# A change to a kernel

A Trainium2 kernel in Tile for eight cores. Each change is traced through the code before it is run; then its result is given, and at the end why.

## The inputs

From the reference program:

~~~python
D_MODEL = 1024
BATCH = 1
SEQ = 512
DEPTH = 2
GRID_W = 64
MEM_LEN = 256
EPS = 1e-6
NA_HEADS = 8
NA_HEAD_DIM = 64
NA_WIN_H_MAX = 8
NA_WIN_W = 16
NA_WIDTH = NA_HEADS * NA_HEAD_DIM
MLA_HEADS = 8
MLA_Q_RANK = 384
MLA_KV_RANK = 256
MLA_NOPE = 64
MLA_ROPE = 32
MLA_V = 64
MLA_QK = MLA_NOPE + MLA_ROPE
MLA_WIDTH = MLA_HEADS * MLA_V
MLA_Q_BLOCK = 128
ROPE_BASE = 10000.0
ROPE_AXIS_FREQS = MLA_ROPE // 4
MIX_WIDTH = NA_WIDTH + MLA_WIDTH
IN_COLS = 3 * NA_WIDTH + MLA_Q_RANK + MLA_KV_RANK + MLA_ROPE
MEM_HEADS = 4
MEM_HEAD_DIM = 128
MEM_WIDTH = MEM_HEADS * MEM_HEAD_DIM
D_FF = 2816
CONV_W = 3
kernel_name = "hybrid_natten_mla_memory_convffn_encoder"
_drawn_inputs = setup_float32
def setup_float32(seed: int = 0) -> dict:
    key = jax.random.key(0)
    ks = iter(jax.random.split(key, 32))
    L = DEPTH
    return {
        "x": jax.random.normal(next(ks), (BATCH, SEQ, D_MODEL), jnp.float32),
        "mem": jax.random.normal(next(ks), (BATCH, MEM_LEN, D_MODEL), jnp.float32),
        "mix_norm_g": _g(next(ks), (L, D_MODEL)),
        "w_in": _w(next(ks), (L, D_MODEL, IN_COLS), D_MODEL),
        "na_q_g": _g(next(ks), (L, NA_HEAD_DIM)),
        "na_k_g": _g(next(ks), (L, NA_HEAD_DIM)),
        "na_rpb": 0.02 * jax.random.normal(next(ks), (L, NA_HEADS, 2 * NA_WIN_H_MAX - 1, 2 * NA_WIN_W - 1), jnp.float32),
        "q_lat_g": _g(next(ks), (L, MLA_Q_RANK)),
        "kv_lat_g": _g(next(ks), (L, MLA_KV_RANK)),
        "w_uq": _w(next(ks), (L, MLA_Q_RANK, MLA_HEADS * MLA_QK), MLA_Q_RANK),
        "w_ukv": _w(next(ks), (L, MLA_KV_RANK, MLA_HEADS * (MLA_NOPE + MLA_V)), MLA_KV_RANK),
        "mla_q_g": _g(next(ks), (L, MLA_QK)),
        "mla_k_g": _g(next(ks), (L, MLA_QK)),
        "grp_out_g": _g(next(ks), (L, MIX_WIDTH)),
        "w_out": _w(next(ks), (L, MIX_WIDTH, D_MODEL), MIX_WIDTH),
        "mem_norm_g": _g(next(ks), (L, D_MODEL)),
        "mem_tok_norm_g": _g(next(ks), (L, D_MODEL)),
        "mem_w_q": _w(next(ks), (L, D_MODEL, MEM_WIDTH), D_MODEL),
        "mem_w_kv": _w(next(ks), (L, D_MODEL, 2 * MEM_WIDTH), D_MODEL),
        "mem_q_g": _g(next(ks), (L, MEM_HEAD_DIM)),
        "mem_k_g": _g(next(ks), (L, MEM_HEAD_DIM)),
        "mem_w_o": _w(next(ks), (L, MEM_WIDTH, D_MODEL), MEM_WIDTH),
        "ffn_norm_g": _g(next(ks), (L, D_MODEL)),
        "ffn_w_up": _w(next(ks), (L, D_MODEL, 2 * D_FF), D_MODEL),
        "ffn_conv_w": _w(next(ks), (L, CONV_W, 2 * D_FF), CONV_W),
        "ffn_conv_b": 0.02 * jax.random.normal(next(ks), (L, 2 * D_FF), jnp.float32),
        "ffn_w_down": _w(next(ks), (L, D_FF, D_MODEL), D_FF),
    }
def setup_float32(seed=0):
    import zlib
    import numpy as np
    out = dict(_drawn_inputs(seed))
    spreads = {}
    factors = {'na_q_g': 5.543,
     'na_k_g': 4.835,
     'na_rpb': 5.629,
     'q_lat_g': 5.516,
     'kv_lat_g': 2.904,
     'mla_q_g': 5.724,
     'mla_k_g': 5.662,
     'mem_norm_g': 8.0,
     'mem_tok_norm_g': 8.0,
     'mem_q_g': 8.0,
     'mem_k_g': 8.0,
     'ffn_norm_g': 3.941,
     'ffn_conv_b': 3.518}
    for name, (base, spread) in spreads.items():
        noise = np.random.default_rng([zlib.crc32(name.encode()), seed]).standard_normal(out[name].shape)
        drawn = base * np.exp(spread * noise) if base else spread * noise
        out[name] = __import__('jax').numpy.asarray(drawn.astype(out[name].dtype))
    for name, factor in factors.items():
        out[name] = (out[name] * factor).astype(out[name].dtype)
    return out
def setup_inputs():
    return {k: jnp.asarray(v).astype(jnp.bfloat16) for k, v in setup_float32(0).items()}
~~~

## The kernel

This version passes the check below. Parts that the changes do not touch are left out, as marked.

~~~python
import ml_dtypes
import numpy as np
from concourse import bass, mybir
BF = mybir.dt.bfloat16
F16 = mybir.dt.float16
F32 = mybir.dt.float32
F32R = mybir.dt.float32r
ACTF = mybir.ActivationFunctionType
OP = mybir.AluOpType
AX = mybir.AxisListType
GROUPS = [list(range(8))]
EPS = 1e-6
# ... lines 13 to 16 left out
def _consts():
# ... lines 18 to 22 left out
    cs = np.ones((128, 512), np.float32)
# ... lines 24 to 45 left out
    mats = np.concatenate([ident, anti, ones, blk, o96, dup, swp], 1)
    oh = np.zeros((8, 16, 128), np.float32)
    for c in range(16):
        for r_ in range(8):
            oh[r_, c, c * 8 + r_] = 1
    masks = np.zeros((128, 3, 32, 8), np.float32)
    for qp in range(128):
        cq = 15 - qp // 8
        for var, base in enumerate((16, 0, 48)):
            ca = base + cq
            lo = min(max(ca - 8, 0), 48)
            for ck in range(32):
                ka = base - 8 + ck
                if not (lo <= ka < lo + 16):
                    masks[qp, var, ck] = NEG
    return cs, mats, masks.reshape(128, 768), oh.reshape(8, 2048)
class K:
    pass
def kernel(tc, ins, outs):
    nc = tc.nc
    out = outs[0]
# ... lines 67 to 77 stand in the diff
    tt = nc.vector.tensor_tensor
    stt = nc.vector.scalar_tensor_tensor
    ts = nc.vector.tensor_scalar
    with (
        tc.sbuf_pool(name="cst", bufs=1) as cst,
        tc.sbuf_pool(name="wts", bufs=1) as wts,
        tc.sbuf_pool(name="w16", bufs=3) as w16,
        tc.sbuf_pool(name="w1", bufs=1) as w1,
        tc.sbuf_pool(name="b8", bufs=2) as b8,
        tc.sbuf_pool(name="b4", bufs=2) as b4,
        tc.sbuf_pool(name="t2", bufs=4) as t2,
        tc.sbuf_pool(name="fa", bufs=6) as fa,
        tc.sbuf_pool(name="ha", bufs=6) as ha,
        tc.sbuf_pool(name="sm", bufs=4) as sm,
        tc.sbuf_pool(name="xp", bufs=2) as xp,
        tc.psum_pool(name="ps", bufs=8) as pp,
    ):
        def ps(name):
# ... lines 96 to 122 stand in the diff
        for l in range(2):
            pd = nc.dram_tensor(f"rpbpad{l}", [1, 512], BF)
            gp(out=pd[:], in_=zpad[:])
            gp(out=pd[0:1, PAD:PAD + 465], in_=ins["na_rpb"][l].rearrange("h a b -> h (a b)"))
            tp_ = ha.tile([8, 288], BF, name=f"TP{l}", tag="h")
            gp(out=tp_[:, 0:264], in_=bass.AP(pd, PAD - 8, [[31, 8], [1, 264]]))
# ... lines 129 to 145 stand in the diff
            gp(out=GS[56 + 8 * l:64 + 8 * l, 0:64], in_=ins["grp_out_g"][l, 0:512].rearrange("(k p) -> k p", p=64))
# ... lines 147 to 153 stand in the diff
        m16 = cst.tile([128, 3, 128], F16, name="m16")
        nc.vector.tensor_copy(m16[:], mats[:, 0:3, :])
        ident16, anti16, ones16 = m16[:, 0, :], m16[:, 1, :], m16[:, 2, :]
        mr = cst.tile([128, 3, 128], F32R, name="mr")
        nc.vector.tensor_copy(mr[:], mats[:, 2:5, :])
        onesR, blkR, o96R = mr[:, 0, :], mr[:, 1, :], mr[:, 2, :]
        xps = pp.tile([128, 8, 64], BF, name="xps", tag="ps")
        for k in range(8):
# ... lines 162 to 200 stand in the diff
                bp = pp.tile([128, 8, 32], F32, name="bp", tag="ps")
                for c in range(16):
                    src = TP[l][:, c:c + 248].rearrange("j (r e) -> j r e", e=31)
                    win = bass.AP(src.tensor, src.offset, [src.ap[0], (31, 8), (1, 32)])
                    mm(bp[:], oh[:, c, :], win, start=c == 0, stop=c == 15)
                bm = cst.tile([128, 3, 32, 8], F16, name=f"BM{l}")
                for v in range(3):
                    tt(bm[:, v], bp[:].rearrange("p r c -> p c r"), masks[:, v], OP.add)
                BM.append(bm)
        def load_weights(l):
# ... lines 211 to 254 stand in the diff
            M.tok = b4.tile([128, 2, 1024], BF, name="memtok", tag="b4")
            nc.sync.dma_start(out=M.tok[:], in_=ins["mem"][0].rearrange("(b p) d -> p b d", p=128))
            M.w = wts.tile([128, 8, 2, 128], BF, name="memw", tag="wmo")
            src = ins["mem_w_kv"].rearrange("l (k p) (h n) -> l p k h n", p=128, h=2)
            for h in range(2):
                nc.sync.dma_start(
                    out=M.w[:, :, h, :],
                    in_=src[bass.ds(pid // 4, 1), :, :, h, bass.ds((pid % 4) * 128, 128)].rearrange("l p k n -> (l p) k n"))
        epsc = cst.tile([128, 1], F32, name="epsc")
        nc.vector.memset(epsc[:], EPS)
        def nparts(o):
            return 0
        def rstd(o, i):
            n = o.shape[0]
            base = nparts(o)
            act(o, i, ACTF.Ln, bias=epsc[base:base + n, :])
            act(o, o, ACTF.Exp, scale=-0.5)
        def hilo(dst_hi, dst_lo, src):
            act(dst_hi, src, ACTF.Copy)
            if dst_lo is not None:
                tt(dst_lo, src, dst_hi, OP.subtract)
        def xnorm(xT, grow, lo, nm):
            sq = fa.tile([128, 8, 64], F32R, name="sq" + nm, tag="f")
            act(sq[:], xT[:], ACTF.Square, scale=1.0 / 32.0)
            st = ps("st" + nm)
            for k in range(8):
                mm(st[:, 0:64], onesR, sq[:, k, :], start=k == 0, stop=k == 7)
# ... lines 282 to 288 stand in the diff
                tt(hi[:], xg[:], rb, OP.mult)
                return [hi]
            tt(xg[:], xg[:], rb, OP.mult)
            lot = ha.tile([128, 8, 64], F16, name="lo" + nm, tag="h")
            hilo(hi[:], lot[:], xg[:])
            return [hi, lot]
        def mem_kv():
            mT = b8.tile([128, 8, 256], F32, name="mT", tag="b8")
            for kk in range(2):
# ... lines 298 to 304 stand in the diff
            st = ps("mst")
            for k in range(8):
                mm(st[:, 0:256], onesR, sq[:, k, :], start=k == 0, stop=k == 7)
            r = fa.tile([128, 256], F32, name="mr_", tag="f")
            rstd(r[:], st[:, 0:256])
            tt(mT[:], mT[:], GB[:, 48:56].unsqueeze(2).to_broadcast([128, 8, 256]), OP.mult)
            tt(mT[:], mT[:], r[:].unsqueeze(1).to_broadcast([128, 8, 256]), OP.mult)
            hi = b4.tile([128, 8, 256], F16, name="mhi", tag="b4")
            lo = b4.tile([128, 8, 256], F16, name="mlo", tag="b4")
            hilo(hi[:], lo[:], mT[:])
            snd = t2.tile([128, 768], F16, name="msnd", tag="t2")
            kp = ps("mkp")
            for k in range(8):
                for i, h in enumerate((hi, lo)):
                    mm(kp[:, 0:256], M.w[:, k, 0, :], h[:, k, :], start=k == 0 and i == 0, stop=k == 7 and i == 1)
            sk = fa.tile([128, 256], F32R, name="msk", tag="f")
            act(sk[:], kp[:, 0:256], ACTF.Square, scale=128 ** -0.5)
            st2 = ps("mst2")
            mm(st2[:, 0:256], onesR, sk[:], start=True, stop=True)
            rk = fa.tile([128, 256], F32, name="mrk", tag="f")
            rstd(rk[:], st2[:, 0:256])
            kf = fa.tile([128, 256], F32, name="mkf", tag="f")
            tt(kf[:], kp[:, 0:256], rk[:], OP.mult)
            hilo(snd[:, 0:256], snd[:, 256:512], kf[:])
            vp = ps("mvp")
            for b in range(2):
                for k in range(8):
                    for i, h in enumerate((hi, lo)):
                        mm(vp[:, b * 128:(b + 1) * 128], h[:, k, b * 128:(b + 1) * 128], M.w[:, k, 1, :], start=k == 0 and i == 0, stop=k == 7 and i == 1)
            nc.vector.tensor_copy(snd[:, 512:768], vp[:, 0:256])
            M.kv = w1.tile([128, 8, 768], F16, name="memkv")
            bcast([(M.kv[:], snd[:], dict(repeat="R p f -> S p R f"))])
        def bcast(items):
            with tc.collective(replica_groups=GROUPS, shared_outs=[o for o, _, _ in items], sems=len(items)) as cc:
                incs = [cc.remote_dma_broadcast_einops(o, i, remote_sem=s, **kw) for (o, i, kw), s in zip(items, cc.sems)]
                for (o, _, _), n, s in zip(items, incs, cc.sems):
                    cc.wait_inc(s, n, acquire=[o])
        def residual(xT, p, nm):
            xn = xp.tile([128, 8, 64], F32, name="xT" + nm, tag="xT")
            tt(xn[:], xT[:], p[:].rearrange("p (k t) -> p k t", k=8), OP.add)
            return xn
        def layer(l, xT, W):
            HL = l == 0
            npart = 2 if HL else 1
# ... lines 349 to 360 left out
            for k in range(8):
                for hh in h:
                    mm(krp[64:128, 0:64], W.lat[:, k, 640:704], hh[:, k, :], start=n == 0, stop=n == 8 * npart - 1)
                    n += 1
            lsq = fa.tile([128, 5, 64], F32R, name="lsq", tag="f")
            act(lsq[:, 0:3, :], lps[:, 0:192].rearrange("p (m t) -> p m t", m=3), ACTF.Square, scale=384 ** -0.5)
            act(lsq[:, 3:5, :], lps[:, 192:320].rearrange("p (m t) -> p m t", m=2), ACTF.Square, scale=1.0 / 16.0)
            lst = ps("lst")
            for mchunk in range(3):
                mm(lst[:, 0:64], onesR, lsq[:, mchunk, :], start=mchunk == 0, stop=mchunk == 2)
            for mchunk in range(3, 5):
                mm(lst[:, 64:128], onesR, lsq[:, mchunk, :], start=mchunk == 3, stop=mchunk == 4)
            lr = sm.tile([128, 2, 64], F32, name="lr", tag="s")
            rstd(lr[:], lst[:, 0:128].rearrange("p (a t) -> p a t", a=2))
            lat32 = fa.tile([128, 5, 64], F32, name="lat32", tag="f")
            for mchunk in range(5):
                gcol = 72 + 3 * l + mchunk if mchunk < 3 else 78 + 2 * l + mchunk - 3
                stt(lat32[:, mchunk, :], lps[:, mchunk * 64:(mchunk + 1) * 64], GA[:, gcol:gcol + 1], lr[:, 0 if mchunk < 3 else 1, :], OP.mult, OP.mult)
            lat = [ha.tile([128, 5, 64], F16, name="lath", tag="h")]
# ... lines 380 to 392 stand in the diff
            zst = ps("zst")
# ... lines 394 to 407 stand in the diff
                for k in range(8):
                    for hh in h:
                        mm(vps[64 * g:64 * g + 64, 0:256], hh[:, k, :], W.v[:, k, g * 256:(g + 1) * 256], start=n == 0, stop=n == 8 * npart - 1)
                        n += 1
            sv = w1.tile([64, 2, 8, npart, 64], F16, name="sv" + t, tag="sv")
            def vout(p, which):
                for g in range(2):
                    src = p[64 * g:64 * g + 64, 0:256].rearrange("p (h d) -> p h d", h=4)
                    act(sv[:, which, 4 * g:4 * g + 4, 0, :], src, ACTF.Copy)
                    if HL:
                        tt(sv[:, which, 4 * g:4 * g + 4, 1, :], src, sv[:, which, 4 * g:4 * g + 4, 0, :], OP.subtract)
            vout(vps, 0)
            qp = ps("qp")
            for hd in range(8):
# ... lines 422 to 428 stand in the diff
                n = 0
                for k in range(2):
                    for la in lat:
                        mm(kp[0:64, hd * 64:(hd + 1) * 64], W.ukv[:, k, hd, 0:64], la[:, 3 + k, :], start=n == 0, stop=n == 2 * npart - 1)
                        n += 1
            vlp = ps("vlp")
            for g in range(2):
                n = 0
                for k in range(2):
                    for la in lat:
                        mm(vlp[64 * g:64 * g + 64, 0:256], la[:, 3 + k, :], W.ukv[:, k, 4 * g:4 * g + 4, 64:128], start=n == 0, stop=n == 2 * npart - 1)
                        n += 1
            vout(vlp, 1)
            qsq = fa.tile([128, 512], F32R, name="qsq", tag="f")
            act(qsq[:], qp[:], ACTF.Square, scale=96 ** -0.5)
            ksq = fa.tile([128, 8, 64], F32R, name="ksq", tag="f")
            act(ksq[0:64], kp[0:64, :].rearrange("p (h t) -> p h t", h=8), ACTF.Square, scale=96 ** -0.5)
            act(ksq[64:128], krp[64:128, 0:64].unsqueeze(1).to_broadcast([64, 8, 64]), ACTF.Square, scale=96 ** -0.5)
            qst = ps("qst")
            mm(qst[:], o96R, qsq[:], start=True, stop=True)
# ... lines 449 to 458 left out
            sml = b4.tile([128, 8, 2 * npart, 64], F16, name="sml" + t, tag="b4")
            q32 = fa.tile([128, 8, 64], F32, name="q32", tag="f")
            tt(q32[:], qp[:].rearrange("p (h t) -> p h t", h=8), Tq[l][:].unsqueeze(1).to_broadcast([128, 8, 64]), OP.mult)
            k32 = fa.tile([128, 8, 64], F32, name="k32", tag="f")
            kd = k32 if HL else None
            kq_ = k32[:] if HL else sml[:, :, 1, :]
            tt(kq_[0:64], kp[0:64, :].rearrange("p (h t) -> p h t", h=8), kr[0:64], OP.mult)
            tt(kq_[64:128], krr[64:128, 0:64].unsqueeze(1).to_broadcast([64, 8, 64]), kr[64:128], OP.mult)
            if HL:
                tt(q32[:], q32[:], qr[:].rearrange("p (h t) -> p h t", h=8), OP.mult)
                hilo(sml[:, :, 0, :], sml[:, :, 1, :], q32[:])
                hilo(sml[:, :, 2, :], sml[:, :, 3, :], k32[:])
            else:
                tt(sml[:, :, 0, :], q32[:], qr[:].rearrange("p (h t) -> p h t", h=8), OP.mult)
            rml = b4.tile([128, 2 * npart, 8, 64], F16, name="rml" + t, tag="b4")
            vna = w1.tile([64, npart, 8, 128], F16, name="vna" + t, tag="vna")
            nc.gpsimd.memset(vna[:, 0, :, 64:128], 1.0)
            vml = w1.tile([128, npart, 4, 128], F16, name="vml" + t, tag="vml")
            nc.gpsimd.memset(vml[:, 0, :, 0:64], 1.0)
# ... lines 478 to 492 stand in the diff
                nk = (s1 - s0 + 1) * 64
                var, off = ((1, 8) if b == 0 else (2, 0) if b == 3 else (0, 0))
                sp = ps("sna_")
                pairs = [(0, 0), (1, 0), (0, 1)] if HL else [(0, 0)]
                mm(sp[:, 0:nk], anti16, BM[l][:, var, off:off + nk // 8, :], start=True, stop=False)
                for i, (qa, ka) in enumerate(pairs):
                    mm(sp[:, 0:nk], qna[:, qa, 2 * b:2 * b + 2, :].rearrange("p r t -> p (r t)"), kna[:, ka, s0:s1 + 1, :], start=False, stop=i == len(pairs) - 1)
                nm_ = sm.tile([128, 1], F32, name="nmx", tag="s")
                nc.vector.tensor_reduce(nm_[:], sp[:, 0:nk], AX.X, OP.max, negate=True)
                P = ha.tile([128, 256], F16, name="Pna", tag="h")
                act(P[:, 0:nk], sp[:, 0:nk], ACTF.Exp, bias=nm_[:])
                tp = pp.tile([64, 4, 128], F16, name="tna", tag="ps")
                for j in range(nk // 64):
                    nc.tensor.transpose(tp[:, j, :], P[:, j * 64:(j + 1) * 64], ident16)
                PT = ha.tile([64, 4, 128], F16, name="PTna", tag="h")
                nc.vector.tensor_copy(PT[:, 0:nk // 64, :], tp[:, 0:nk // 64, :])
                n = 0
                for a in range(npart):
                    for j in range(nk // 64):
                        mm(ona[:, b * 128:(b + 1) * 128], vna[:, a, s0 + j, :], PT[:, j, :], start=n == 0, stop=n == npart * (nk // 64) - 1)
# ... lines 513 to 519 left out
            for b in range(4):
                sp = ps("sml_")
                pairs = [(0, 2), (1, 2), (0, 3)] if HL else [(0, 1)]
                for i, (qa, ka) in enumerate(pairs):
                    mm(sp[:], rml[:, qa, 2 * b:2 * b + 2, :].rearrange("p r t -> p (r t)"), rm(ka), start=i == 0, stop=i == len(pairs) - 1)
                nm_ = sm.tile([128, 1], F32, name="nmx", tag="s")
                nc.vector.tensor_reduce(nm_[:], sp[:], AX.X, OP.max, negate=True)
                P = ha.tile([128, 512], F16, name="Pml", tag="h")
                act(P[:], sp[:], ACTF.Exp, bias=nm_[:])
                tp = pp.tile([128, 4, 128], F16, name="tml", tag="ps")
                for j in range(4):
                    nc.tensor.transpose(tp[:, j, :], P[:].rearrange("p (k j) -> p j k", j=4)[:, j, :], ident16)
                PT = ha.tile([128, 4, 128], F16, name="PTml", tag="h")
                act(PT[:], tp[:], ACTF.Copy)
                n = 0
                for a in range(npart):
                    for j in range(4):
                        mm(oml[:, b * 128:(b + 1) * 128], vml[:, a, j, :], PT[:, j, :], start=n == 0, stop=n == npart * 4 - 1)
                        n += 1
            rs2 = fa.tile([128, 512], F32, name="rs2", tag="f")
            nc.vector.reciprocal(rs2[64:128, :], oml[0:64, :])
# ... lines 541 to 546 stand in the diff
            for k in range(8):
                mm(ost[:, 0:64], blkR, osq[:, k, :], start=k == 0, stop=k == 7)
            orr = sm.tile([128, 64], F32, name="orr", tag="s")
            rstd(orr[:], ost[:, 0:64])
            og = fa.tile([128, 8, 64], F32, name="og", tag="f")
            tt(og[:], ro[:], GB[:, 56 + 8 * l:64 + 8 * l].unsqueeze(2).to_broadcast([128, 8, 64]), OP.mult)
            oh = [ha.tile([128, 8, 64], F16, name="oh", tag="h")]
            ob = orr[:].unsqueeze(1).to_broadcast([128, 8, 64])
            if HL:
                oh.append(ha.tile([128, 8, 64], F16, name="ol", tag="h"))
                tt(og[:], og[:], ob, OP.mult)
                hilo(oh[0][:], oh[1][:], og[:])
            else:
                tt(oh[0][:], og[:], ob, OP.mult)
            def proj(w, nk, rhs, nm):
                p = ps(nm)
                for mchunk in range(8):
                    n = 0
                    for k in range(nk):
                        for hh in rhs:
# ... lines 567 to 569 left out
            xT = residual(xT, proj(W.out, 8, oh, "yo"), "b" + t)
# ... lines 571 to 584 left out
            mq = [ha.tile([128, 256], F16, name="mqh", tag="h")]
            if HL:
                mq32 = fa.tile([128, 256], F32, name="mq32", tag="f")
                mq.append(ha.tile([128, 256], F16, name="mql", tag="h"))
# ... lines 589 to 593 left out
            for hp in range(2):
                for e in range(2):
                    hd = 2 * hp + e
# ... lines 597 to 612 left out
            mo = ps("mo")
# ... lines 614 to 623 left out
            xT = residual(xT, proj(W.mo, 4, [om], "ymo"), "c" + t)
# ... lines 625 to 628 left out
            for m in range(3):
                mp = 128 if m < 2 else 96
                conv = []
                for half in range(2):
                    up = ps("up")
# ... lines 634 to 647 left out
                    stt(c3[0:mp, :], ub[0:mp, 16:528], cw[:, 2:3], c2[0:mp, :], OP.mult, OP.add)
                    conv.append(c3)
                th = fa.tile([128, 512], F32, name="th", tag="f")
                act(th[0:mp, :], conv[0][0:mp, :], ACTF.Exp, scale=-1.0)
                p2 = fa.tile([128, 512], F32, name="p2", tag="f")
                ts(th[0:mp, :], th[0:mp, :], 1.0, None, OP.add)
                nc.vector.reciprocal(th[0:mp, :], th[0:mp, :])
                tt(p2[0:mp, :], th[0:mp, :], conv[0][0:mp, :], OP.mult)
                sa = ha.tile([128, 8, 64], F16, name="sa", tag="h")
                tt(sa[0:mp].rearrange("p s t -> p (s t)"), p2[0:mp, :], conv[1][0:mp, :], OP.mult)
                ra = w1.tile([128, 8, 64], F16, name="ra", tag=f"ra{m}")
                bcast([(ra[0:mp], sa[0:mp], dict(rearrange="R p S f -> S p R f"))])
                racts.append(ra)
            yd = ps("yd")
            for mchunk in range(8):
                n = 0
                for m in range(3):
                    mp = 128 if m < 2 else 96
                    for r_ in range(8):
                        mm(yd[:, mchunk * 64:(mchunk + 1) * 64], W.dn[m][0:mp, r_, mchunk * 128:(mchunk + 1) * 128], racts[m][0:mp, r_, :], start=n == 0, stop=n == 23)
# ... lines 668 to 675 stand in the diff
        od = out[0].rearrange("(r q c) d -> c r q d", r=8, c=8)
        for g in range(2):
            fp = ps("fp")
            for k in range(4):
                nc.tensor.transpose(fp[0:64, k * 128:(k + 1) * 128], xT[:, g * 4 + k, :], identf)
            ob16 = t2.tile([64, 512], BF, name="ob16", tag="t2")
            nc.vector.tensor_copy(ob16[:], fp[0:64, :])
            eo = b8.tile([64, 8, 512], BF, name="eo", tag="b8")
            bcast([(eo[:], ob16[:], dict(repeat="R p f -> S p R f"))])
            for cl in range(8):
                nc.sync.dma_start(out=od[cl, :, :, g * 512:(g + 1) * 512], in_=eo[cl * 8:(cl + 1) * 8])
~~~

## The check

Each version is built for the chip and then run in the instruction-level simulator with its race detector on. The run must end, and the outputs must be finite and agree with the reference within bounds. A version can fail by a data race, a semaphore race, a deadlock, NaN or inf, wrong values, a read of memory that it has not written, or a refusal by the build. The simulator fills memory that was never written with NaN and refuses most reads of bytes that still belong to an earlier tile. Tile gives a tile its slot at its first write; tiles of one tag take their slots in the order in which the code first writes them, while other ready work may be reordered; a deadlock over slots is found when the kernel is built.

## Change 1, to the kernel above

~~~diff
--- before.py
+++ after.py
@@ -67,11 +67,11 @@
     ins = {n: v[:] for n, v in ins.items()}
     cs_np, mats_np, masks_np, oh_np = _consts()
     cs_d = nc.inline_tensor(cs_np, name="c_cs")
-    mats_d = nc.inline_tensor(mats_np, name="c_mats")
-    masks_d = nc.inline_tensor(masks_np, name="c_masks")
+    mats_d = nc.inline_tensor(mats_np.astype(ml_dtypes.bfloat16), name="c_mats")
+    masks_d = nc.inline_tensor(masks_np.astype(ml_dtypes.bfloat16), name="c_masks")
     oh_d = nc.inline_tensor(oh_np.astype(ml_dtypes.bfloat16), name="c_oh")
-    idb_d = nc.inline_tensor(np.eye(128).astype(ml_dtypes.bfloat16), name="c_idb")
     pid = nc.sync.partition_id()
+    pida = nc.scalar.partition_id()
     nc.scalar.preload_act_table_set("natural_log_exp_and_others")
     mm = nc.tensor.matmul
     act = nc.scalar.activation
@@ -96,27 +96,28 @@
             return pp.tile([128, 512], F32, name=name, tag="ps")
         xtok = t2.tile([64, 1024], BF, name="xtok", tag="t2")
         xsrc = ins["x"][0].rearrange("(r c) d -> c r d", c=64)
-        for cl in range(8):
-            nc.sync.dma_start(out=xtok[cl * 8:(cl + 1) * 8, :], in_=xsrc[bass.ds(pid * 8 + cl, 1), :, :].rearrange("c r d -> (c r) d"))
+        for cl in range(4):
+            for eng, pe_, c_ in ((nc.sync, pid, cl), (nc.scalar, pida, cl + 4)):
+                eng.dma_start(out=xtok[c_ * 8:(c_ + 1) * 8, :], in_=xsrc[bass.ds(pe_ * 8 + c_, 1), :, :].rearrange("c r d -> (c r) d"))
         gd = nc.scalar.dma_start
-        identb = cst.tile([128, 128], BF, name="identb")
-        gd(out=identb[:], in_=idb_d[:])
+        gp = nc.gpsimd.dma_start
+        GM = w1.tile([16, 128], BF, name="GM")
+        gp(out=GM[:], in_=ins["mix_norm_g"].rearrange("l (k p) -> (l k) p", p=128))
+        mats = cst.tile([128, 7, 128], BF, name="mats")
+        gd(out=mats[:], in_=mats_d[:].rearrange("p (m c) -> p m c", m=7))
+        identb = mats[:, 0, :]
         GR = w1.tile([128, 128], BF, name="GR")
         nc.vector.memset(GR[:], 0.0)
         GS = w1.tile([128, 128], BF, name="GS")
         nc.vector.memset(GS[:], 0.0)
-        mats = b8.tile([128, 7, 128], F32, name="mats", tag="b8")
-        gd(out=GR[0:16, :], in_=ins["mix_norm_g"].rearrange("l (k p) -> (l k) p", p=128))
-        gd(out=mats[:], in_=mats_d[:].rearrange("p (m c) -> p m c", m=7))
-        gp = nc.gpsimd.dma_start
         gp(out=GR[72:78, :], in_=ins["q_lat_g"].rearrange("l (k p) -> (l k) p", p=128))
         gp(out=GR[78:82, :], in_=ins["kv_lat_g"].rearrange("l (k p) -> (l k) p", p=128))
-        gd(out=GR[82:84, 0:64], in_=ins["na_q_g"])
-        gd(out=GR[84:86, 0:64], in_=ins["na_k_g"])
         gp(out=GR[90:92, 0:96], in_=ins["mla_q_g"])
         gp(out=GR[92:94, 0:96], in_=ins["mla_k_g"])
+        for a in range(2):
+            gp(out=GR[82:84, a * 64:a * 64 + 64], in_=ins["na_q_g"])
+            gp(out=GR[84:86, a * 64:a * 64 + 64], in_=ins["na_k_g"])
         cs = cst.tile([128, 64], F32, name="cs")
-        nc.sync.dma_start(out=cs[:], in_=cs_d[:, bass.ds(pid * 64, 64)])
         TP = []
         zpad = ha.tile([1, 512], BF, name="zpad", tag="h")
         nc.vector.memset(zpad[:], 0.0)
@@ -129,17 +130,18 @@
             TP.append(tp_)
         oh = b4.tile([8, 16, 128], BF, name="oh", tag="b4")
         gp(out=oh[:], in_=oh_d[:].rearrange("j (c q) -> j c q", c=16))
-        masks = b4.tile([128, 3, 32, 8], F32, name="masks", tag="b4")
+        masks = b4.tile([128, 3, 32, 8], BF, name="masks", tag="b4")
         gp(out=masks[:], in_=masks_d[:].rearrange("p (v c r) -> p v c r", v=3, r=8))
-        nc.sync.dma_start(out=GS[48:56, :], in_=ins["mem_tok_norm_g"].rearrange("l (k p) -> (l k) p", p=128)[bass.ds((pid // 4) * 8, 8), :])
         CR = w1.tile([16, 384], BF, name="CR")
         nc.vector.memset(CR[:], 0.0)
-        for l in range(2):
-            for j in range(3):
-                nc.sync.dma_start(out=CR[l * 8 + 2 * j:l * 8 + 2 * j + 2, 0:352],
-                                  in_=ins["ffn_conv_w"][l, j].rearrange("(h c) -> h c", h=2)[:, bass.ds(pid * 352, 352)])
-            nc.sync.dma_start(out=CR[l * 8 + 6:l * 8 + 8, 0:352],
-                              in_=ins["ffn_conv_b"][l].rearrange("(h c) -> h c", h=2)[:, bass.ds(pid * 352, 352)])
+        def late_vectors():
+            nc.sync.dma_start(out=GS[48:56, :], in_=ins["mem_tok_norm_g"].rearrange("l (k p) -> (l k) p", p=128)[bass.ds((pid // 4) * 8, 8), :])
+            for l in range(2):
+                for j in range(3):
+                    nc.sync.dma_start(out=CR[l * 8 + 2 * j:l * 8 + 2 * j + 2, 0:352],
+                                      in_=ins["ffn_conv_w"][l, j].rearrange("(h c) -> h c", h=2)[:, bass.ds(pid * 352, 352)])
+                nc.sync.dma_start(out=CR[l * 8 + 6:l * 8 + 8, 0:352],
+                                  in_=ins["ffn_conv_b"][l].rearrange("(h c) -> h c", h=2)[:, bass.ds(pid * 352, 352)])
         gp(out=GS[16:32, :], in_=ins["mem_norm_g"].rearrange("l (k p) -> (l k) p", p=128))
         gp(out=GS[32:48, :], in_=ins["ffn_norm_g"].rearrange("l (k p) -> (l k) p", p=128))
         for l in range(2):
@@ -147,7 +149,8 @@
             gp(out=GS[56 + 8 * l:64 + 8 * l, 64:128], in_=ins["grp_out_g"][l, 512:1024].rearrange("(k p) -> k p", p=64))
         gp(out=GS[86:88, :], in_=ins["mem_q_g"])
         gp(out=GS[88:90, :], in_=ins["mem_k_g"])
-        keep = cst.tile([128, 2, 128], F32, name="keep")
+        keep = cst.tile([128, 3, 128], F32, name="keep")
+        nc.vector.tensor_copy(keep[:, 2, :], mats[:, 6, :])
         nc.vector.tensor_copy(keep[:, 0, :], mats[:, 0, :])
         nc.vector.tensor_copy(keep[:, 1, :], mats[:, 5, :])
         identf = keep[:, 0, :]
@@ -162,39 +165,45 @@
             nc.tensor.transpose(xps[:, k, :], xtok[:, k * 128:(k + 1) * 128], identb[0:64, 0:64])
         xT = xp.tile([128, 8, 64], F32, name="xT", tag="xT")
         nc.vector.tensor_copy(xT[:], xps[:])
-        gps = pp.tile([128, 128], BF, name="gps", tag="ps")
-        nc.tensor.transpose(gps[:], GR[:], identb[:])
+        gmp = pp.tile([128, 16], BF, name="gmp", tag="ps")
+        nc.tensor.transpose(gmp[:], GM[:], identb[0:16, 0:16])
+        GX = cst.tile([128, 16], F32, name="GX")
+        nc.vector.tensor_copy(GX[:], gmp[:])
         GA = cst.tile([128, 128], F32, name="GA")
-        nc.vector.tensor_copy(GA[:], gps[:])
-        gsw = pp.tile([128, 4], F32, name="gsw", tag="ps")
-        mm(gsw[:], mats[:, 6, :], GA[:, 90:94], start=True, stop=True)
-        nc.vector.tensor_copy(GA[:, 90:94], gsw[:])
-        gps2 = pp.tile([128, 128], BF, name="gps2", tag="ps")
-        nc.tensor.transpose(gps2[:], GS[:], identb[:])
         GB = cst.tile([128, 128], F32, name="GB")
-        nc.vector.tensor_copy(GB[:], gps2[:])
-        cps = pp.tile([128, 3, 16], BF, name="cps", tag="ps")
-        for m in range(3):
-            nc.tensor.transpose(cps[:, m, :], CR[:, m * 128:(m + 1) * 128], identb[0:16, 0:16])
         C = cst.tile([128, 3, 16], F32, name="C")
-        nc.vector.tensor_copy(C[:], cps[:])
         Cv = C[:].rearrange("p m (l j h) -> p l h m j", l=2, j=4)
         gna, gmem, Tq, Tk = [], [], [], []
-        for l in range(2):
-            a = cst.tile([128, 1], F32, name=f"gna{l}")
-            nc.vector.memset(a[:], 1.0)
-            stt(a[0:64, :], GA[0:64, 82 + l:83 + l], 0.125, GA[0:64, 84 + l:85 + l], OP.mult, OP.mult)
-            gna.append(a)
-            b = cst.tile([128, 1], F32, name=f"gmem{l}")
-            stt(b[:], GB[:, 86 + l:87 + l], 128 ** -0.5, GB[:, 88 + l:89 + l], OP.mult, OP.mult)
-            gmem.append(b)
-            q = cst.tile([128, 64], F32, name=f"Tq{l}")
-            ts(q[:], cs[:], GA[:, 90 + l:91 + l], 96 ** -0.5, OP.mult, OP.mult)
-            ts(q[0:64, :], q[0:64, :], GA[0:64, 92 + l:93 + l], None, OP.mult)
-            Tq.append(q)
-            k_ = cst.tile([128, 64], F32, name=f"Tk{l}")
-            ts(k_[:], cs[:], GA[:, 92 + l:93 + l], None, OP.mult)
-            Tk.append(k_)
+        def gains_a():
+            gps = pp.tile([128, 128], BF, name="gps", tag="ps")
+            nc.tensor.transpose(gps[:], GR[:], identb)
+            nc.vector.tensor_copy(GA[:], gps[:])
+            gsw = pp.tile([128, 4], F32, name="gsw", tag="ps")
+            mm(gsw[:], keep[:, 2, :], GA[:, 90:94], start=True, stop=True)
+            nc.vector.tensor_copy(GA[:, 90:94], gsw[:])
+            for l in range(2):
+                a = cst.tile([128, 1], F32, name=f"gna{l}")
+                stt(a[:], GA[:, 82 + l:83 + l], 0.125, GA[:, 84 + l:85 + l], OP.mult, OP.mult)
+                gna.append(a)
+                q = cst.tile([128, 64], F32, name=f"Tq{l}")
+                ts(q[:], cs[:], GA[:, 90 + l:91 + l], 96 ** -0.5, OP.mult, OP.mult)
+                ts(q[0:64, :], q[0:64, :], GA[0:64, 92 + l:93 + l], None, OP.mult)
+                Tq.append(q)
+                k_ = cst.tile([128, 64], F32, name=f"Tk{l}")
+                ts(k_[:], cs[:], GA[:, 92 + l:93 + l], None, OP.mult)
+                Tk.append(k_)
+        def gains_b():
+            gps2 = pp.tile([128, 128], BF, name="gps2", tag="ps")
+            nc.tensor.transpose(gps2[:], GS[:], identb)
+            nc.vector.tensor_copy(GB[:], gps2[:])
+            cps = pp.tile([128, 3, 16], BF, name="cps", tag="ps")
+            for m in range(3):
+                nc.tensor.transpose(cps[:, m, :], CR[:, m * 128:(m + 1) * 128], identb[0:16, 0:16])
+            nc.vector.tensor_copy(C[:], cps[:])
+            for l in range(2):
+                b = cst.tile([128, 1], F32, name=f"gmem{l}")
+                stt(b[:], GB[:, 86 + l:87 + l], 128 ** -0.5, GB[:, 88 + l:89 + l], OP.mult, OP.mult)
+                gmem.append(b)
         BM = []
         def bias_tables():
             for l in range(2):
@@ -211,44 +220,57 @@
             W = K()
             d = nc.sync.dma_start
             wi = ins["w_in"][l].rearrange("(k p) n -> p k n", p=128)
+            if l == 0:
+                d2 = d
+            else:
+                d2 = d
             W.lat = wts.tile([128, 8, 704], BF, name="wlat")
-            d(out=W.lat[:, :, 0:672], in_=wi[:, :, 1536:2208])
-            W.qk = wts.tile([128, 8, 8, 2, 64], BF, name="wqk")
-            for k in range(8):
-                for a in range(2):
-                    d(out=W.qk[:, k, :, a, :], in_=wi[:, k, a * 512:(a + 1) * 512].rearrange("p (h c) -> p h c", h=8))
-            W.v = wts.tile([128, 8, 512], BF, name="wv", tag="wvq")
-            d(out=W.v[:], in_=wi[:, :, 1024:1536])
-            W.uq = wts.tile([128, 3, 8, 128], BF, name="wuq")
-            uq = ins["w_uq"][l].rearrange("(k p) (h c) -> p k h c", p=128, c=96)
-            for k in range(3):
-                d(out=W.uq[:, k, :, 0:96], in_=uq[:, k])
+            for k in range(0, 8, 2):
+                d(out=W.lat[:, k:k + 2, 0:672], in_=wi[:, k:k + 2, 1536:2208])
+            if l == 0:
+                d(out=cs[:], in_=cs_d[:, bass.ds(pid * 64, 64)])
+            W.uq = wts.tile([128, 3, 768], BF, name="wuq")
+            d(out=W.uq[:], in_=ins["w_uq"][l].rearrange("(k p) n -> p k n", p=128))
             W.ukv = wts.tile([128, 2, 8, 128], BF, name="wukv")
             d(out=W.ukv[:].rearrange("p k h c -> p k (h c)"), in_=ins["w_ukv"][l].rearrange("(k p) n -> p k n", p=128))
+            W.qk = wts.tile([128, 8, 1024], BF, name="wqk")
+            for k in range(0, 8, 2):
+                d(out=W.qk[:, k:k + 2], in_=wi[:, k:k + 2, 0:1024])
+            W.v = wts.tile([128, 8, 512], BF, name="wv", tag="wvq")
+            for k in range(0, 8, 4):
+                d(out=W.v[:, k:k + 4], in_=wi[:, k:k + 4, 1024:1536])
             nc.gpsimd.tensor_copy(W.lat[:, :, 672:688], W.lat[:, :, 656:672])
             nc.gpsimd.tensor_copy(W.lat[:, :, 688:704], W.lat[:, :, 640:656])
+            W.uqs = wts.tile([128, 3, 8, 32], BF, name="wuqs")
+            uqv = W.uq[:].rearrange("p k (h c) -> p k h c", h=8)
             for k in range(3):
-                nc.gpsimd.tensor_copy(W.uq[:, k, :, 96:112], W.uq[:, k, :, 80:96])
-                nc.gpsimd.tensor_copy(W.uq[:, k, :, 112:128], W.uq[:, k, :, 64:80])
+                nc.gpsimd.tensor_copy(W.uqs[:, k, :, 0:16], uqv[:, k, :, 80:96])
+                nc.gpsimd.tensor_copy(W.uqs[:, k, :, 16:32], uqv[:, k, :, 64:80])
             if l == 0:
                 load_mem()
+                late_vectors()
             W.out = w16.tile([128, 8, 1024], BF, name="wout", tag="w16")
             wo = ins["w_out"][l]
-            d(out=W.out[0:64], in_=wo[0:512].rearrange("(r p) n -> p r n", p=64))
-            d(out=W.out[64:128], in_=wo[512:1024].rearrange("(r p) n -> p r n", p=64))
+            for r_ in range(0, 8, 2):
+                for hf in range(2):
+                    d(out=W.out[64 * hf:64 * hf + 64, r_:r_ + 2], in_=wo[512 * hf + 64 * r_:512 * hf + 64 * r_ + 128].rearrange("(r p) n -> p r n", p=64))
             W.mq = wts.tile([128, 8, 512], BF, name="wmq", tag="wvq")
-            d(out=W.mq[:], in_=ins["mem_w_q"][l].rearrange("(k p) n -> p k n", p=128))
+            for k in range(0, 8, 2):
+                d(out=W.mq[:, k:k + 2], in_=ins["mem_w_q"][l].rearrange("(k p) n -> p k n", p=128)[:, k:k + 2])
             W.mo = wts.tile([128, 4, 1024], BF, name="wmo", tag="wmo")
-            d(out=W.mo[:], in_=ins["mem_w_o"][l].rearrange("(k p) n -> p k n", p=128))
+            for k in range(4):
+                d(out=W.mo[:, k], in_=ins["mem_w_o"][l].rearrange("(k p) n -> p k n", p=128)[:, k])
             W.up = wts.tile([128, 8, 2, 352], BF, name="wup")
             up = ins["ffn_w_up"][l].rearrange("(k p) (h n) -> p k h n", p=128, h=2)
-            for h in range(2):
-                d(out=W.up[:, :, h, :], in_=up[:, :, h, bass.ds(pid * 352, 352)])
+            for k in range(0, 8, 2):
+                for h in range(2):
+                    d(out=W.up[:, k:k + 2, h, :], in_=up[:, k:k + 2, h, bass.ds(pid * 352, 352)])
             W.dn = [w16.tile([128, 8, 1024], BF, name=f"wdn{m}", tag="w16") for m in range(3)]
             dn = ins["ffn_w_down"][l].rearrange("(r q) n -> q r n", q=352)
             for m in range(3):
                 mp = 128 if m < 2 else 96
-                d(out=W.dn[m][0:mp], in_=dn[m * 128:m * 128 + mp])
+                for r_ in range(8):
+                    d(out=W.dn[m][0:mp, r_], in_=dn[m * 128:m * 128 + mp, r_])
             return W
         M = K()
         def load_mem():
@@ -282,7 +304,7 @@
             r = sm.tile([128, 64], F32, name="r" + nm, tag="s")
             rstd(r[:], st[:, 0:64])
             xg = fa.tile([128, 8, 64], F32, name="xg" + nm, tag="f")
-            tt(xg[:], xT[:], (GA if grow < 16 else GB)[:, grow:grow + 8].unsqueeze(2).to_broadcast([128, 8, 64]), OP.mult)
+            tt(xg[:], xT[:], (GX if grow < 16 else GB)[:, grow:grow + 8].unsqueeze(2).to_broadcast([128, 8, 64]), OP.mult)
             hi = ha.tile([128, 8, 64], F16, name="hi" + nm, tag="h")
             rb = r[:].unsqueeze(1).to_broadcast([128, 8, 64])
             if not lo:
@@ -298,7 +320,7 @@
                 mps = pp.tile([128, 4, 256], BF, name="mps", tag="ps")
                 for k in range(4):
                     for b in range(2):
-                        nc.tensor.transpose(mps[:, k, b * 128:(b + 1) * 128], M.tok[:, b, (kk * 4 + k) * 128:(kk * 4 + k + 1) * 128], identb[:])
+                        nc.tensor.transpose(mps[:, k, b * 128:(b + 1) * 128], M.tok[:, b, (kk * 4 + k) * 128:(kk * 4 + k + 1) * 128], identb)
                 nc.vector.tensor_copy(mT[:, kk * 4:kk * 4 + 4, :], mps[:])
             sq = b8.tile([128, 8, 256], F32R, name="msq", tag="b8")
             act(sq[:], mT[:], ACTF.Square, scale=1.0 / 32.0)
@@ -380,13 +402,14 @@
             if HL:
                 lat.append(ha.tile([128, 5, 64], F16, name="latl", tag="h"))
             hilo(lat[0][:], lat[1][:] if HL else None, lat32[:])
+            if HL:
+                bias_tables()
             zp = ps("zp")
-            for hd in range(8):
+            for m in range(8):
                 n = 0
                 for k in range(8):
-                    wv = W.qk[:, k, hd].rearrange("p a d -> p (a d)")
                     for hh in h:
-                        mm(zp[:, hd * 64:(hd + 1) * 64], wv, hh[:, k, :], start=n == 0, stop=n == 8 * npart - 1)
+                        mm(zp[:, m * 64:(m + 1) * 64], W.qk[:, k, m * 128:(m + 1) * 128], hh[:, k, :], start=n == 0, stop=n == 8 * npart - 1)
                         n += 1
             zsq = fa.tile([128, 512], F32R, name="zsq", tag="f")
             act(zsq[:], zp[:], ACTF.Square, scale=0.125)
@@ -394,14 +417,24 @@
             mm(zst[:], blkR, zsq[:], start=True, stop=True)
             zr = fa.tile([128, 512], F32, name="zr", tag="f")
             rstd(zr[:], zst[:])
-            sna = t2.tile([128, 8, npart, 64], F16, name="sna" + t, tag="t2")
+            nab = b8.tile([64, 2, 8, 2, npart, 64], F16, name="nab" + t, tag="b8")
+            sna = nab[:, 0].rearrange("p (m b) q a t -> p m b q a t", b=2)
+            zp3 = zp[:].rearrange("p (a b) -> p a b", a=8)
+            zr3 = zr[:].rearrange("p (a b) -> p a b", a=8)
             if HL:
-                z32 = fa.tile([128, 8, 64], F32, name="z32", tag="f")
-                stt(z32[:].rearrange("p a b -> p (a b)"), zp[:], gna[l][:], zr[:], OP.mult, OP.mult)
-                hilo(sna[:, :, 0, :], sna[:, :, 1, :], z32[:])
+                z32 = fa.tile([128, 2, 4, 64], F32, name="z32", tag="f")
+                stt(z32[:, 0], zp3[:, 0:4], gna[l][:], zr3[:, 0:4], OP.mult, OP.mult)
+                tt(z32[:, 1], zp3[:, 4:8], zr3[:, 4:8], OP.mult)
+                for b in range(2):
+                    pr = slice(64 * b, 64 * b + 64)
+                    for q in range(2):
+                        hilo(sna[:, :, b, q, 0, :], sna[:, :, b, q, 1, :], z32[pr, q])
             else:
-                stt(sna[:, :, 0, :], zp[:].rearrange("p (a b) -> p a b", a=8), gna[l][:], zr[:].rearrange("p (a b) -> p a b", a=8), OP.mult, OP.mult)
-            rna = t2.tile([128, npart, 8, 64], F16, name="rna" + t, tag="t2")
+                for b in range(2):
+                    pr = slice(64 * b, 64 * b + 64)
+                    stt(sna[:, :, b, 0, 0, :], zp3[pr, 0:4], gna[l][pr, :], zr3[pr, 0:4], OP.mult, OP.mult)
+                    tt(sna[:, :, b, 1, 0, :], zp3[pr, 4:8], zr3[pr, 4:8], OP.mult)
+            rna = nab[:, 1].rearrange("p r q a t -> p (r q a t)").rearrange("p (q a r t) -> p q a r t", q=2, a=npart, r=8)
             vps = ps("vps")
             for g in range(2):
                 n = 0
@@ -422,7 +455,12 @@
                 n = 0
                 for k in range(3):
                     for la in lat:
-                        mm(qp[:, hd * 64:(hd + 1) * 64], W.uq[:, k, hd, :], la[:, k, :], start=n == 0, stop=n == 3 * npart - 1)
+                        mm(qp[0:96, hd * 64:(hd + 1) * 64], W.uq[:, k, hd * 96:(hd + 1) * 96], la[:, k, :], start=n == 0, stop=n == 3 * npart - 1)
+                        n += 1
+                n = 0
+                for k in range(3):
+                    for la in lat:
+                        mm(qp[96:128, hd * 64:(hd + 1) * 64], W.uqs[:, k, hd, :], la[:, k, :], start=n == 0, stop=n == 3 * npart - 1, tile_position=(0, 96))
                         n += 1
             kp = ps("kp")
             for hd in range(8):
@@ -478,15 +516,13 @@
             if HL:
                 nc.gpsimd.memset(vna[:, 1, :, 64:128], 0.0)
                 nc.gpsimd.memset(vml[:, 1, :, 0:64], 0.0)
-            bcast([(rna[:], sna[:], dict(rearrange="R p S a t -> S p a R t")),
+            bcast([(rna.rearrange("p q a r t -> p (q a) r t"), nab[:, 0].rearrange("p s q a t -> p s (q a) t"), dict(rearrange="R p S a t -> S p a R t")),
                    (vna[:, :, :, 0:64], sv[:, 0], dict(rearrange="R p S a t -> S p a R t"))])
             bcast([(rml[:], sml[:], dict(rearrange="R p S a t -> S p a R t")),
                    *((vml[:, a, :, 64:128], sv[:, 1, :, a, :], dict(rearrange="R (a b) S f -> S (R a) b f", sizes=dict(a=16, b=4))) for a in range(npart))])
             so = t2.tile([128, 8, 64], F32 if HL else F16, name="so" + t, tag="t2")
             sof = so[:].rearrange("p s t -> p (s t)")
-            kna = t2.tile([64, npart, 8, 64], F16, name="kna" + t, tag="t2")
-            nc.vector.tensor_copy(kna[:], rna[64:128])
-            qna = rna[0:64]
+            qna, kna = rna[:, 0], rna[:, 1]
             ona = ps("ona")
             for b in range(4):
                 s0, s1 = max(2 * b - 1, 0), min(2 * b + 2, 7)
@@ -541,6 +577,9 @@
             tt(sof[64:128, :], oml[64:128, :], rs2[64:128, :], OP.mult)
             ro = t2.tile([128, 8, 64], F32 if HL else F16, name="ro" + t, tag="t2")
             bcast([(ro[:], so[:], dict(rearrange="R p S f -> S p R f"))])
+            if HL:
+                gains_b()
+                mem_kv()
             osq = fa.tile([128, 8, 64], F32R, name="osq", tag="f")
             act(osq[:], ro[:], ACTF.Square, scale=512 ** -0.5)
             ost = ps("ost")
@@ -668,8 +707,7 @@
                         n += 1
             return residual(xT, yd, "d" + t)
         W0 = load_weights(0)
-        bias_tables()
-        mem_kv()
+        gains_a()
         xT = layer(0, xT, W0)
         W1 = load_weights(1)
         xT = layer(1, xT, W1)
~~~

### Trace

1. The diff, hunk by hunk.
   - Constants: `mats`, `masks` become BF; `idb_d` goes; `pida` is added for the scalar queue.
   - Loads: `xtok` is split over two queues; `GM` is added; `mats` moves from `b8` to `cst`; `identb` becomes a view; `GR` rows 82:86 are filled in both column halves; the `cs` load moves.
   - `masks` stays in tag "b4"; the `GS[48:56]` and `CR` loads move into `late_vectors`.
   - `keep` gains a third matrix.
   - Gains are split into `GX`, `gains_a`, `gains_b`.
   - `load_weights`: split DMAs, new `wqk` and `wuq` layouts, new `wuqs`.
   - `xnorm` reads `GX`; `mem_kv` uses `identb` as an AP.
   - Layer: `bias_tables()` moves behind `hilo(lat...)`; `zp` columns become pairs of heads; `nab` (tag "b8") replaces `sna`, `rna`, `kna`; `qp` is filled in two parts.
   - `gains_b(); mem_kv()` move behind the `ro` broadcast in layer 0. The tail calls `gains_a()` before the layer.

2. Early operands. `GM` is [16,128], transposed with `identb[0:16, 0:16]` into `gmp` [128,16], copied to `GX`. `grow < 16` selects `GX` for the mix norm, whose columns are 0 to 15 = l*8+k. The memsets of `GR` and `GS` precede their row loads in code, and Tile orders the overlap. `identb` is `mats[:, 0, :]`, whose DMA is issued before the transposes. The identity, ones and swap entries are small whole numbers if the names hold; the lines that build them are left out.

3. Moved reads. Who writes `cs` before `gains_a`? `d(out=cs[:], ...)` inside `load_weights(0)`, which is called first. Who writes `GS[48:56]` and `CR` before `gains_b`? `late_vectors()`, in the same call. `gna`, `Tq`, `Tk` are filled by `gains_a()` before `layer(0, ...)`, and `gmem` by `gains_b()` behind the `ro` broadcast, before the memory attention. `BM` is filled behind `lat`, before `anti16, BM[l]` is used.

4. Tag "h" with 6 slots: `zpad`, `TP0`, `TP1`, then `hi`, `lo`, `lath`, `latl`. Can the later `bias_tables` block there? `zpad` is read by a DMA issued early and frees its slot, leaving exactly TP0, TP1, hi, lo, lath, latl = 6. Nothing printed needs a seventh before `bias_tables` releases `TP`.

5. `nab`: with `m` the column block of `zp`, partitions 64b to 64b+63 hold head 2m+b for q (m 0..3) or k (m 4..7). `sna` splits s into (m b), so s = 2m+b is the head. The free order after s is (q, a, t). The receiving view takes `nab[:, 1]` flat as (q a r t): 2*2*8*64 = 2048 elements in layer 0, the same count as 8*2*2*64. `qna, kna = rna[:, 0], rna[:, 1]` both start at partition 0, so the old `kna` copy is not needed. The gains also fit: `gna` covers 128 rows because `GR` is duplicated.

6. A point inside `nab`: for b = 1, `hilo` runs `tt(dst_lo, src, dst_hi, OP.subtract)` with `src` = `z32[64:128, q]` and `dst_hi` on partitions 0:64. Both are SBUF inputs in different quadrants. The Trainium skill's VectorE page says the compiler back end refuses such a `tensor_tensor` with NCC_IBIR297. Tile itself traces it and adds waits for the hang case, so any such refusal would come after scheduling, if that back end is the one in the build. It stays open as a candidate for H.

7. `qp`: `W.uq[:, k, hd*96:(hd+1)*96]` gives 96 output partitions; `W.uqs[:, k, hd, :]` gives 32 at partitions 96:128 with tile column 96. The two groups lie in different quadrants of one bank (0 to 2 and 3), so the start flags of one clear no bits of the other. The TensorE rule that the column tile equals the output's start partition is met.

8. Tag "b4", `bufs=2`. Which tiles does the code write, in order? Formerly: `oh`, `masks`, `memtok`, then `mhi`, `mlo` in `mem_kv`, then `sml`, `rml` in the layer. Now `mem_kv` stands behind the `ro` broadcast, so the order is `oh`, `masks`, `memtok` (in `load_mem`, called by `load_weights(0)`), `sml0`, `rml0`, `mhi`, `mlo`.
   - First trips: `oh` takes slot A, `masks` slot B.
   - `memtok` waits on the sync queue until `bias_tables` frees one. What `bias_tables` and the work before it need from sync (`xtok`, `W.lat`, `cs`) is issued earlier, so this passes. Say `memtok` gets A.
   - `sml0` then takes B, written by `hilo(sml[:, :, 0, :], ...)`.
   - `rml0` is first written by `bcast([(rml[:], sml[:], ...)])`. Its source `sml0` is still held in B by that very broadcast. So it needs A, which `memtok` holds.

9. When does `memtok` leave A? Its only readers are the transposes `nc.tensor.transpose(mps[:, k, ...], M.tok[...], identb)` in `mem_kv`. Can they be pulled forward as ready work? They first-write `mps`, of tag "ps". In that tag's code order `mps` comes after the `sml_` scores and `oml`, which are read from or follow `rml0` (`rml[:, qa, ...]`, `PT` from `P`). Tiles of one tag are first written in code order, so `mps` cannot be written before `sml_`, and `sml_` cannot be written before `rml0` arrives.
   The cycle is: `rml0` needs the slot of `memtok`; `memtok` needs the transposes into `mps`; `mps` comes after `sml_`; `sml_` needs `rml0`. The choice of A or B for `memtok` changes nothing, since `memtok`, `sml0` and `rml0` are three live tiles over two slots.

10. Remaining tags. "b8": `nab0`, `mT`, `msq`; `mT` takes the second slot and `msq` waits for `nab0`, whose readers are before it. "wmo": `memw`, then `W.mo` waits on sync until `mem_kv`, whose loads are all issued ahead of it. Neither forms another cycle.

11. Weighing. The slot cycle of step 9 is fixed by the code order and meets every schedule; it is found while the slots of Tile are allotted at build time. The quadrant question of step 6 could be refused by a back-end check, but that check works on scheduled code and so would be reached later. The expected first failure is a deadlock over the "b4" slots.

Verdict before the run: it deadlocks (chance of passing: 4 in 100).

### Result

The version deadlocked.

~~~text
concourse.bass_interp.DeadlockException: Deadlock detected!
Tile vml1_2288 (needed by I-2289, InstMemset from kernel.py::515) is waiting for a slot of tag 'vml' of pool 'w1' (bufs=1); all of that tag's slots are held by vml0_874.
Tile wmo_268 (needed by I-269, InstDMACopy from kernel.py::262) is waiting for a slot of tag 'wmo' (without tag= or offset=, a tile's tag is its name) of pool 'wts' (bufs=1); all of that tag's slots are held by memw_242.
Tile rml0_871 (needed by I-885, InstRemoteDMABroadcastHostgenTriggerAnt from kernel.py::360) is waiting for a slot of tag 'b4' of pool 'b4' (bufs=2); all of that tag's slots are held by memtok_240, sml0_860.
Tile wdn2_284 (needed by I-301, InstDMACopy from kernel.py::273) is waiting for a slot of tag 'w16' of pool 'w16' (bufs=3); all of that tag's slots are held by wdn0_282, wdn1_283, wout_254.
Tile wv_1934 (needed by I-1935, InstDMACopy from kernel.py::241) is waiting for a slot of tag 'wvq' of pool 'wts' (bufs=1); all of that tag's slots are held by wmq_263.
Tile wup_1965 (needed by I-1966, InstDMACopy from kernel.py::267) is waiting for a slot of tag 'wup' (without tag= or offset=, a tile's tag is its name) of pool 'wts' (bufs=1); all of that tag's slots are held by wup_273.
If the tiles on a line above must be live at the same time, raise bufs= for their tag or give some of them another tag.
Core 0, ins I-887, InstRemoteDMABroadcastHostgenTriggerAnt from kernel.py::361 deadlocked waiting for instruction I-885, InstRemoteDMABroadcastHostgenTriggerAnt from kernel.py::360 to complete in instruction I-887
Core 0, ins I-888, InstRemoteDMABroadcastHostgenTriggerAnt from kernel.py::361 deadlocked waiting for instruction I-885, InstRemoteDMABroadcastHostgenTriggerAnt from kernel.py::360 to complete in instruction I-888
Core 0, ins I-888, InstRemoteDMABroadcastHostgenTriggerAnt from kernel.py::361 deadlocked waiting for instruction I-887, InstRemoteDMABroadcastHostgenTriggerAnt from kernel.py::361 to start in instruction I-888
[cut]
~~~

## Trying a fix

Steps 8 and 9 found this: `rml0_871` waits for a "b4" slot, and `memtok_240` and `sml0_860` hold both. The moved `mem_kv()` set it off. `memtok` needs a slot outside "b4"; the two of "b8" suffice without enlarging a pool.

~~~diff
--- before.py
+++ after.py
@@ -275,5 +275,5 @@
         M = K()
         def load_mem():
-            M.tok = b4.tile([128, 2, 1024], BF, name="memtok", tag="b4")
+            M.tok = b8.tile([128, 2, 1024], BF, name="memtok", tag="b8")
             nc.sync.dma_start(out=M.tok[:], in_=ins["mem"][0].rearrange("(b p) d -> p b d", p=128))
             M.w = wts.tile([128, 8, 2, 128], BF, name="memw", tag="wmo")
~~~

"b8" now takes `memtok`, `nab0`, `mT`, `msq`. `mT` gets `nab0`'s slot after the neighbourhood scores, and `msq` gets `memtok`'s after its transposes. In "b4", `sml0` and `rml0` follow `oh` and `masks`, then `mhi` and `mlo`. The 4096 bytes of `memtok` fit the 8192-byte slot, so no space is added. Left-out users of "b8" are a small risk; the cross-quadrant subtract of step 6 is the larger one. Chance of passing: 74 in 100.

The patched version passed the check.

The run confirms that `memtok` outside "b4" ends the slot cycle; the patched version was not run on a chip. The patch cures the fault and keeps every move of the change. It gives up a free "b8" slot: `mT` now waits for `nab0`. "`memtok` needs a slot outside "b4"" is too strong: a third "b4" slot would also break the cycle, if the space allows.

## Why change 1 failed

The deciding rule is the stated one that tiles of one tag are first written in code order, here in two tags at once: "b4" lacked a slot, and the order in "ps" kept the transposes that would free one behind the scores. Before the change, `mem_kv()` stood ahead of `layer(0, ...)`, so the last reads of `memtok` came before the layer's two "b4" tiles.

On a chip. The build stops while the instructions are being ordered, so no program exists and nothing reaches a chip.

The trace in hindsight. The forecast was right, by the true cause. Steps 8 and 9 decided it, and they hold.

Recounts hold: `nab` has 2\*8\*2\*64 = 2048 elements per half and partition in layer 0, and step 4 has six "h" tiles with `zpad` freed. Step 4 passes over left-out lines before `lath`, so its "Nothing printed" is the limit of that count.

Step 6's doubt, `tt(dst_lo, src, dst_hi, OP.subtract)` with SBUF inputs in different quadrants, did not stop the patched version, which keeps that line: this check does not refuse it.

One statement is inexact: step 5 gives head 2m+b for k with m 4..7, but for k the head is 2(m-4)+b. That is the index that `sna` uses, since `z32[:, 1]` starts again at column block 4. The verdict does not rest on it.

To carry over. When a call that holds the last readers of a tile is moved later, list the tiles first written between that tile's load and the new place under the same tag, and check that `bufs` covers those live together, including a broadcast's source and destination. Too few slots make a deadlock only where something also keeps those last readers from running earlier, as the order in "ps" does here.
